# A change to a kernel

A Trainium2 kernel in Tile. Each change is traced through the code before it is run; then its result is given, and at the end why.

## The inputs

From the reference program:

~~~python
D_MODEL = 1024
BATCH = 1
SEQ = 512
DEPTH = 2
GRID_W = 64
CTX_LEN = 256
N_EVEN = (DEPTH + 1) // 2
N_ODD = DEPTH // 2
H_A = 4
DK_A = 128
DV_A = 128
H_B = 4
DK_B = 64
DV_B = 128
CONV_W = 3
CHUNK = 32
MIX_W = H_A * DV_A + H_B * DV_B
N_HEADS_C = 8
N_KV_C = 2
GROUP_C = N_HEADS_C // N_KV_C
HEAD_DIM = 128
AXIS_DIM = HEAD_DIM // 2
Q_BLOCK = 128
ROPE_THETA = 10000.0
D_QKV_C = (N_HEADS_C + 2 * N_KV_C) * HEAD_DIM
D_FF = ((8 * D_MODEL // 3 + 255) // 256) * 256
AB_SPLIT = (H_A * DK_A, H_A * DV_A, H_A * DV_A, H_A * DK_A, H_A * DK_A,
            2 * H_B * DK_B, H_B * DV_B, H_B * DV_B, 4 * H_B)
D_AB_IN = sum(AB_SPLIT)
kernel_name = "hybrid_hgrn2_mlstm_gqa_prefix_dit"
_drawn_inputs = setup_inputs
def setup_inputs(seed: int = 0) -> dict:
    key = jax.random.key(seed)
    ks = jax.random.split(key, 20)
    f32 = jnp.float32
    def nrm(k, shape, s):
        return jax.random.normal(k, shape, f32) * s
    ig_b = nrm(ks[11], (N_EVEN, 2, H_B), 0.01)
    fg_b = jnp.linspace(3.0, 6.0, H_B, dtype=f32) + nrm(ks[12], (N_EVEN, 2, H_B), 0.01)
    return {
        "x": nrm(ks[0], (BATCH, SEQ, D_MODEL), 1.0),
        "c": nrm(ks[1], (BATCH, D_MODEL), 1.0),
        "ctx": nrm(ks[2], (BATCH, CTX_LEN, D_MODEL), 1.0),
        "c_ctx": nrm(ks[3], (D_MODEL,), 1.0),
        "ada_w": nrm(ks[4], (DEPTH, D_MODEL, 6 * D_MODEL), 0.5 * D_MODEL ** -0.5),
        "ada_b": nrm(ks[5], (DEPTH, 6 * D_MODEL), 0.02),
        "norm_g": 1.0 + nrm(ks[6], (DEPTH, 4, D_MODEL), 0.02),
        "ffn_w_in": nrm(ks[7], (DEPTH, D_MODEL, 2 * D_FF), D_MODEL ** -0.5),
        "ffn_w_out": nrm(ks[8], (DEPTH, D_FF, D_MODEL), D_FF ** -0.5),
        "ab_w_in": nrm(ks[9], (N_EVEN, D_MODEL, D_AB_IN), D_MODEL ** -0.5),
        "ab_conv": nrm(ks[10], (N_EVEN, CONV_W, 2 * H_B * DK_B), CONV_W ** -0.5),
        "ab_gate_b": jnp.stack([ig_b, fg_b], axis=2).reshape(N_EVEN, 4, H_B),
        "hgrn_lb": nrm(ks[13], (2, DEPTH + 1, H_A * DK_A), 0.1),
        "ab_out_g": 1.0 + nrm(ks[14], (N_EVEN, MIX_W), 0.02),
        "ab_w_out": nrm(ks[15], (N_EVEN, MIX_W, D_MODEL), MIX_W ** -0.5),
        "attn_w_qkv": nrm(ks[16], (N_ODD, D_MODEL, D_QKV_C), D_MODEL ** -0.5),
        "attn_qk_g": 1.0 + nrm(ks[17], (N_ODD, 2, HEAD_DIM), 0.02),
        "attn_w_out": nrm(ks[18], (N_ODD, N_HEADS_C * HEAD_DIM, D_MODEL), (N_HEADS_C * HEAD_DIM) ** -0.5),
    }
def setup_inputs(seed=0):
    import zlib
    import numpy as np
    out = dict(_drawn_inputs(seed))
    spreads = {}
    factors = {'norm_g': 2.846, 'hgrn_lb': 5.124, 'ab_out_g': 8.0, 'attn_qk_g': 8.0}
    for name, (base, spread) in spreads.items():
        noise = np.random.default_rng([zlib.crc32(name.encode()), seed]).standard_normal(out[name].shape)
        drawn = base * np.exp(spread * noise) if base else spread * noise
        out[name] = __import__('jax').numpy.asarray(drawn.astype(out[name].dtype))
    for name, factor in factors.items():
        out[name] = (out[name] * factor).astype(out[name].dtype)
    return out
~~~

## The kernel

This version passes the check below. Parts that the changes do not touch are left out, as marked.

~~~python
from contextlib import ExitStack
import numpy as np
import concourse.bass as bass
import concourse.tile as tile
from concourse import mybir
from concourse._compat import with_exitstack
F32 = mybir.dt.float32
F32R = mybir.dt.float32r
BF16 = mybir.dt.bfloat16
I32 = mybir.dt.int32
AF = mybir.ActivationFunctionType
ALU = mybir.AluOpType
AX = mybir.AxisListType
PSUM = bass.MemoryType.PSUM
DRAM = bass.MemoryType.DRAM
P = 128
D = 1024
KD = D // P
CTX = 256
LAT = 512
T = CTX + LAT
NT = T // P
DFF = 2816
NF = DFF // P
EPS = 1e-6
WB = 6
RB = 3
EB = 3
NPJ = 10
NT3 = 9
GRID_W = 64
STEPS = (1, 1, 2, 3, 4)
L1D = 2
QB = 3
PRB = 3
# ... lines 36 to 55 stand in the diff
    c[:, C_RST:C_RST + T] = (np.arange(T) % 32 != 0)[None, :]
    pos = np.arange(LAT)
    inv = np.power(np.float32(10000.0), -np.arange(0, 64, 2, dtype=np.float32) / np.float32(64)).astype(np.float32)
    ang = np.stack([(pos // GRID_W).astype(np.float32)[:, None] * inv,
                    (pos % GRID_W).astype(np.float32)[:, None] * inv], axis=1)
    cos, sin = np.cos(ang), np.sin(ang)
    cosf = np.concatenate([cos, cos], axis=-1).reshape(LAT, P)
    sinf = np.concatenate([-sin, sin], axis=-1).reshape(LAT, P)
    rope = np.stack([cosf, sinf], axis=0).astype(np.float32)
    return c, rope
SB = 1
SA = (0, 0)
SC = 3
SD = 2
L1E = 3
PI = 3
FB = "3sTSTsTSTT" + "aasAASbsbBSBccCC" * 3 + "aaAAbbBBccCC"
A0 = (2, 2, 2)
A1 = (3, 3, 2)
A2 = (2, 1, 2)
ND = 2
VL, QF, OT = 3, 3, (0, 7, 9, 11)
YC = 704
HALVES = ((slice(0, 512),) * 2, (slice(512, 1024),) * 2)
class Net:
    def __init__(self, ctx, tc, ins, out, dbg=None):
        self.ctx, self.tc, self.nc = ctx, tc, tc.nc
        self.i, self.out = ins, out
        self.dbg_out = dbg or {}
        self.n = 0
    def nm(self, s):
        self.n += 1
        return f"{s}_{self.n}"
    def dbg(self, name, ap, sl=None):
        if name in self.dbg_out:
            dst = self.dbg_out[name]
            self.nc.sync.dma_start(dst if sl is None else dst[sl], ap)
    def pool(self, ctx, name, bufs=1, space=None):
        kw = {"reuse_waits": "tile"} if space is None else {"space": space}
        return ctx.enter_context(self.tc.tile_pool(name=name, bufs=bufs, **kw))
    def psa(self):
        return self.ps_a.tile([P, 1024], F32, tag="psa", name=self.nm("psa"))
    def psb(self):
        return self.ps_b.tile([P, 512], F32, tag="psb", name=self.nm("psb"))
    def psc(self):
        return self.ps_c.tile([P, 512], F32, tag="psc", name=self.nm("psc"))
    def wload(self, src, m, n):
        raw = self.wpool.tile([P, m, n], F32, tag="raw", name=self.nm("raw"), bufs=RB)
        self.nc.sync.dma_start(raw, src)
        return raw
    def wsplit(self, dst_pool, tag, src, m, n, scale=None, bufs=None, raw=None):
        nc = self.nc
        if raw is None:
            raw = self.wload(src, m, n)
# ... lines 110 to 120 left out
    def w_main(self, src, m, n, scale=None):
        return self.wsplit(self.wpool, "w", src, m, n, scale, bufs=WB)
    def w_ext(self, src, m, n, scale=None):
        return self.wsplit(self.xpool, "wx", src, m, n, scale, bufs=self.xbufs)
    def w_more(self, src, m, n, scale=None):
        return self.wsplit(self.ypool, "wy", src, m, n, scale, bufs=2)
# ... lines 127 to 129 left out
    def proj_t(self, ps, wh, wl, hh, hl, segs=SEG, nk=KD):
        mm = self.nc.tensor.matmul
        if len(segs) > 1 and max(n for _, _, n in segs) == 256:
            for sg in segs:
                self.proj_t(ps, wh, wl, hh, hl, (sg,), nk)
            return
        for k in range(nk):
            for st, movs in ((wh, (hh, hl)), (wl, (hh,))):
                for mi, mv in enumerate(movs):
                    first = k == 0 and st is wh and mi == 0
                    last = k == nk - 1 and st is wl
                    for o, t0, n in segs:
                        mm(ps[:, o:o + n], st[:, k, :], mv[:, k, t0:t0 + n], start=first, stop=last)
# ... lines 143 to 145 left out
    def proj_n(self, ws, hT, pair):
        mm = self.nc.tensor.matmul
        ps = self.psa()
        hh, hl = hT
        for t in range(2):
            o = ps[:, t * 512:t * 512 + 256]
            t0 = (2 * pair + t) * P
            for k in range(KD):
                wh, wl = ws[k // 4]
                for j, (a, b) in enumerate(((hh, wh), (hh, wl), (hl, wh))):
# ... lines 156 to 194 left out
    def constants(self):
        nc, work = self.nc, self.work
        self.cst = work.tile([P, C_W - P], F32, tag="cst", name="cst", bufs=1)
# ... lines 198 to 200 left out
        nc.sync.dma_start(self.cst, self.i["cst"][:, P:C_W])
        st = self.wpool.tile([P, 1024], F32, tag="raw", name="cst2", bufs=RB)
        nc.sync.dma_start(st[:, 0:C_ALL - C_W], self.i["cst"][:, C_W:])
        r = 0
        for ap, n in ((self.i["hgrn_lb"].rearrange("d j (h p) -> (d j h) p", p=P), 24),
                      (self.i["ab_conv"].rearrange("e w (b p) -> (e w b) p", p=P), 12),
                      (self.i["ab_out_g"].rearrange("e (k p) -> (e k) p", p=P), 8)):
            nc.sync.dma_start(st[r:r + n, 512:512 + P], ap)
            r += n
        ps = self.psb()
        nc.tensor.transpose(ps[:, :r], st[:r, 512:512 + P], self.ident[:r, :r])
        nc.vector.tensor_copy(self.par[:, 80:80 + r], ps[:, :r])
        nc.vector.tensor_copy(self.ident_r, self.ident)
        for d, c in enumerate((C_NF, C_NR)):
            nc.vector.tensor_copy(self.neg_r[d], st[:, c - C_W:c - C_W + P])
        nc.vector.tensor_copy(self.i2_r, st[:, C_I2 - C_W:C_I2 - C_W + 64])
        for n in range(4):
            r0 = C_I2 - C_W + 32 * (n // 2) + 2 * (n % 2)
            nc.vector.tensor_copy(self.selp[:, n, :].rearrange("p (h c) -> p h c", h=2),
                                  st[:, r0:r0 + 2].unsqueeze(2).broadcast_to([P, 2, 64]))
    def params(self):
        nc = self.nc
        ps = self.psb()
# ... lines 224 to 253 left out
    def ada(self, l, kind, acc=None):
# ... lines 255 to 296 left out
        pt = self.psb()
# ... lines 298 to 309 left out
    def gate_tile(self, pool, l, which, v):
        g = pool.tile([P, D], F32, tag="G", name=self.nm("G"), bufs=1)
        self.nc.gpsimd.dma_start(g, self.gates[(l, which)][v:v + 1, :].broadcast_to([P, D]))
        return g
    def new_h(self):
        h = self.hpool.tile([P, KD, T], F32R, tag="h", name=self.nm("hh"), bufs=2)
        l = self.hpool.tile([P, KD, T], F32R, tag="h", name=self.nm("hl"), bufs=2)
        return h, l
    def modulate_pair(self, l, kind, pair, xn, hT, c0=None, keep=None, k2s=range(KD // 2)):
# ... lines 319 to 321 left out
        hh, hl = hT
        for k2 in k2s:
            ps = self.psb()
# ... lines 325 to 329 left out
            ks = slice(2 * k2, 2 * k2 + 2)
# ... lines 331 to 336 left out
            if keep is None:
                ho, lo = hh[:, ks, c0:c0 + 256], hl[:, ks, c0:c0 + 256]
# ... lines 339 to 347 left out
    def begin(self, opool, pool, res):
# ... lines 349 to 351 left out
        self.hT = hh, hl = self.new_h()
        raw = opool.tile([P, NT, D], F32, tag="oall", name="xraw", bufs=1)
        self.prow = self.wpool.tile([P, 1024], F32, tag="raw", name="prow", bufs=RB)
        for r, name in enumerate(("c", "c_ctx")):
            nc.gpsimd.dma_start(self.prow[8 * r:8 * r + 8, 0:P], self.i[name].rearrange(
                "o (k p) -> (o k) p" if r == 0 else "(k p) -> k p", p=P))
        nc.scalar.dma_start(self.ident, self.i["cst"][:, C_ID:C_ID + P])
        nc.gpsimd.dma_start(self.prow[0:64, P:2 * P], self.i["norm_g"].rearrange("l i (k p) -> (l i k) p", p=P))
        nc.gpsimd.dma_start(self.prow[64:80, P:2 * P], self.i["ada_b"][0, 0:2 * D].rearrange("(k p) -> k p", p=P))
        for i in range(NT):
            nc.sync.dma_start(raw[:, i, :], self.x_rows(i))
        rooms = [lambda: self.t3("ada0", (P, 3, 256))] * 9 + [lambda: self.v4("ada0", (P, 3, 256))] * 4
        rooms += [lambda d=d: self.work.tile([P, 3, 256], F32, tag=f"at{d}", name=self.nm("ada0"), bufs=1) for d in range(2)]
# ... lines 365 to 381 left out
        for i in range(NT):
# ... lines 383 to 391 left out
        with ExitStack() as cx:
            self.behind(cx, [cv.ins])
            ps = self.psb()
# ... lines 395 to 401 left out
        xt = [pool.tile([P, T], F32, tag="pj", name=self.nm("xt"), bufs=self.npj) for _ in range(KD)]
# ... lines 403 to 410 left out
        def modulate(k):
            t = xt[k]
            for v, sl in ((1, slice(0, CTX)), (0, slice(CTX, T))):
                nc.vector.tensor_scalar(t[:, sl], t[:, sl], self.ab[:, 0, 0, v, k:k + 1], self.ab[:, 0, 1, v, k:k + 1],
                                        ALU.mult, ALU.add)
            ca = nc.scalar.copy(hh[:, k, :], t)
            cv = nc.vector.tensor_tensor(hl[:, k, :], t, hh[:, k, :].bitcast(F32), ALU.subtract)
            self.begun = [ca.ins, cv.ins]
        last = None
        for what in FB:
            with ExitStack() as cx:
                self.behind(cx, [last] if last else [])
                if what == "3":
                    pa = [self.psa()[:, ALL] for _ in range(2)]
                    pt = [self.psb()[:, :384] for _ in range(2)]
                    for i in range(NT):
# ... lines 427 to 432 left out
                    nc.vector.tensor_copy(xt[2][:, 384:T], pt[1])
                    wsplit(0, [])
                elif what == "T":
                    k = 3 + n["T"]
                    pt = [self.psb()[:, :384] for _ in range(2)]
                    for i in range(NT):
                        last = turn(pt[i // 3][:, i % 3 * P:i % 3 * P + P], k, i)
                    nc.scalar.copy(xt[k][:, 0:384], pt[0])
                    nc.vector.tensor_copy(xt[k][:, 384:T], pt[1])
# ... lines 442 to 451 left out
                elif what == "S":
# ... lines 453 to 456 left out
                    for q in range(2):
# ... lines 458 to 460 left out
                        else:
                            nc.vector.scalar_tensor_tensor(
                                self.ab[:, 0, 0, :, k], o[q], b0[:, KD + k:KD + k + 1],
                                self.par[:, 16 + k:17 + k].broadcast_to([P, 2]), ALU.add, ALU.mult)
# ... lines 465 to 470 left out
                else:
# ... lines 472 to 474 left out
                    if d not in z:
                        z[d] = [self.psb()[:, 0:w] for _, _, w in self.SEG] if d == 2 else self.psa()
                    wh, wl = early[d]
                    for j, (st, mv) in enumerate(((wh, hl),) if lo else ((wh, hh), (wl, hh))):
                        for q, (o, t0, w) in enumerate(self.SEG):
                            dst = z[d][q] if d == 2 else z[d][:, o:o + w]
                            last = mm(dst, st[:, k, :], mv[:, k, t0:t0 + w], start=k == 0 and j == 0 and not lo,
# ... lines 482 to 484 left out
        with ExitStack() as cx:
# ... lines 486 to 489 left out
            for q, (_, t0, w) in enumerate(self.SEG):
# ... lines 491 to 499 left out
    def pj(self, n, shape=(P, T), dt=F32):
        return self.work.tile(list(shape), dt, tag="pj", name=self.nm(n), bufs=self.npj)
    def t3(self, n, shape=(P, T), dt=F32):
# ... lines 503 to 520 left out
    def project_v(self, c0, g, dst):
        ws = self.natural_w(self.i["ab_w_in"][0], c0 + g * 256)
        for pair in range(3):
            ps = self.proj_n(ws, self.hT, pair)
            for hh in range(2):
                self.nc.scalar.copy(dst(pair, 2 * g + hh), ps[:, :, hh * P:(hh + 1) * P])
# ... lines 527 to 536 left out
    def norm_head(self, head):
        nc = self.nc
        o = self.oall[:, :, head * P:(head + 1) * P]
        sq = self.t3("sq", (P, NT, P))
        nc.scalar.activation(sq, o, AF.Square, scale=float(P) ** -0.5)
        ms = self.small.tile([P, NT], F32, tag="ms6", name=self.nm("ms6"), bufs=2)
        nc.vector.tensor_reduce(ms, sq, AX.X, ALU.add)
        r = self.rstd(ms, NT)
        nc.vector.tensor_tensor(o, o, r.unsqueeze(2).broadcast_to([P, NT, P]), ALU.mult)
    def hgrn_scan(self, h, pr):
        nc = self.nc
        q = pr["q"]
        rst = self.cst[:, C_RST - P:C_RST - P + T]
        t3 = self.t3
        keep = {}
        for d in range(2):
# ... lines 553 to 565 left out
            nc.vector.tensor_tensor(bm.rearrange("p (c t) -> p c t", t=32), bv,
                                    bv[:, :, mid:mid + 1].broadcast_to([P, 24, 32]), ALU.subtract)
            qe1 = t3("qe1")
            nc.scalar.activation(qe1, bm, AF.Exp)
            nc.vector.tensor_tensor(qe1, qe1, q, ALU.mult)
            ke1 = bm
            nc.scalar.activation(ke1, bm, AF.Exp, scale=-1.0)
            nc.vector.scalar_tensor_tensor(ke1, sn, oml, ke1, ALU.mult, ALU.mult)
            qe2 = t3("qe2")
            nc.scalar.activation(qe2, b, AF.Exp)
            dec = self.small.tile([P, 24], F32, tag="dec", name=self.nm("dec"), bufs=2)
            nc.vector.tensor_copy(dec, qe2.rearrange("p (c t) -> p c t", t=32)[:, :, last])
            nc.vector.tensor_tensor(qe2, qe2, q, ALU.mult)
            ke2 = t3("ke2")
            nc.vector.tensor_tensor(ke2.rearrange("p (c t) -> p c t", t=32),
                                    bv[:, :, last:last + 1].broadcast_to([P, 24, 32]), bv, ALU.subtract)
            nc.scalar.activation(ke2, ke2, AF.Exp)
            nc.vector.scalar_tensor_tensor(ke2, sn, oml, ke2, ALU.mult, ALU.mult)
            dv = dec.rearrange("p (i c) -> p i c", c=4)
            pre = self.small.tile([P, NT, 4], F32, tag="pre", name=self.nm("pre"), bufs=2)
            suf = self.small.tile([P, NT, 4], F32, tag="suf", name=self.nm("suf"), bufs=2)
            s64 = self.small.tile([P, NT, 4], F32, tag="s64", name=self.nm("s64"), bufs=2)
            dt = self.small.tile([P, NT], F32, tag="dt", name=self.nm("dt"), bufs=2)
            nc.gpsimd.memset(pre, 1.0)
            nc.gpsimd.memset(suf, 1.0)
            nc.gpsimd.memset(s64, 1.0)
            nc.vector.tensor_copy(s64[:, :, 0], dv[:, :, 1])
            nc.vector.tensor_copy(s64[:, :, 3], dv[:, :, 2])
            nc.vector.tensor_copy(pre[:, :, 1], dv[:, :, 0])
            nc.vector.tensor_copy(suf[:, :, 2], dv[:, :, 3])
            nc.vector.tensor_tensor(pre[:, :, 2], dv[:, :, 0], dv[:, :, 1], ALU.mult)
            nc.vector.tensor_tensor(suf[:, :, 1], dv[:, :, 3], dv[:, :, 2], ALU.mult)
            nc.vector.tensor_tensor(pre[:, :, 3], pre[:, :, 2], dv[:, :, 2], ALU.mult)
            nc.vector.tensor_tensor(suf[:, :, 0], suf[:, :, 1], dv[:, :, 1], ALU.mult)
            nc.vector.tensor_tensor(dt, pre[:, :, 3], dv[:, :, 3], ALU.mult)
            sq, sk = (pre, suf) if d == 0 else (suf, pre)
            def c32(ap):
                return ap.rearrange("p (c t) -> p c t", t=32)
            def bc(s):
                return s.rearrange("p i c -> p (i c)").unsqueeze(2).broadcast_to([P, 24, 32])
            q128 = t3("q128")
            nc.vector.tensor_tensor(c32(q128), c32(qe2), bc(sq), ALU.mult)
            k128 = b
            nc.vector.tensor_tensor(c32(k128), c32(ke2), bc(sk), ALU.mult)
            qh, kh = (2, 0) if d == 0 else (0, 2)
            qk64 = t3("qk64", (P, 2, NT, 64))
            q64, k64 = qk64[:, 0], qk64[:, 1]
            for dst, src, c in ((q64, qe2, qh), (k64, ke2, kh)):
                nc.vector.tensor_tensor(
                    dst.rearrange("p i (c t) -> p i c t", t=32),
                    src.rearrange("p (i c t) -> p i c t", c=4, t=32)[:, :, c:c + 2, :],
                    s64[:, :, c:c + 2].unsqueeze(3).broadcast_to([P, NT, 2, 32]), ALU.mult)
            yield
            kn = t3("kn")
            for g in range(2):
                pk = self.psb()
                for j in range(3):
                    i = 3 * g + j
                    nc.tensor.transpose(pk[:, j * P:(j + 1) * P], k128[:, i * P:(i + 1) * P], self.ident)
                nc.scalar.copy(kn[:, g * 384:(g + 1) * 384], pk[:, :384])
            order = [0, 1, 2, 3, 4, 5] if d == 0 else [1, 0, 5, 4, 3, 2]
            st = t3("st", (P, NT, P))
            va = self.va[h]
            for g in range(2):
                pu = self.psb()
                for n in range(3 * g, min(3 * g + 3, 5)):
                    i = order[n]
                    u = pu[:, (n - 3 * g) * P:(n - 3 * g + 1) * P]
                    nc.tensor.matmul(u, kn[:, i * P:(i + 1) * P], va[:, i, :], start=True, stop=True)
                for n in range(3 * g, min(3 * g + 3, 5)):
                    i = order[n]
                    u = pu[:, (n - 3 * g) * P:(n - 3 * g + 1) * P]
                    if n == 0:
                        nc.vector.tensor_copy(st[:, order[1], :], u)
                    else:
# ... lines 641 to 666 stand in the diff
        nc.vector.tensor_tensor(ats, self.at[0].rearrange("p i t -> p (i t)"),
                                self.at[1].rearrange("p i t -> p (i t)"), ALU.add)
        for g in range(2):
            po = self.psb()
            for j in range(3):
                i = 3 * g + j
                seq = [(ats[:, i * P:(i + 1) * P], self.va[h][:, i, :])]
                for d in range(2):
                    if i != (0, 1)[d]:
                        q128, st = keep[d]
                        seq.append((q128[:, i * P:(i + 1) * P], st[:, i, :]))
                for n, (a, v) in enumerate(seq):
                    nc.tensor.matmul(po[:, j * P:(j + 1) * P], a, v, start=n == 0, stop=n == len(seq) - 1)
            nc.scalar.copy(self.oall[:, 3 * g:3 * g + 3, h * P:(h + 1) * P],
                           po[:, :384].rearrange("p (j t) -> p j t", t=P))
    def mixer0(self, opool, pr):
        nc = self.nc
        self.oall = opool.tile([P, NT, D], F32, tag="oall", name="oall", bufs=1)
        self.at = []
        for d in range(2):
            t = self.work.tile([P, NT, P], F32, tag=f"at{d}", name=f"at{d}", bufs=1)
            with ExitStack() as cx:
                self.behind(cx, self.begun)
                nc.vector.memset(t, 0.0)
            self.at.append(t)
        bg = self.background((0, 2), (0, 3), (0, 4))
        self.va, self.vb = {}, {}
        def v_group(c0, g, store, width):
            for h in (2 * g, 2 * g + 1):
                store[h] = self.v4("v", (P, NT, width))
                if width > P:
                    nc.gpsimd.memset(store[h][:, :, P:width], 1.0)
            self.project_v(c0, g, lambda pair, h: store[h][:, 2 * pair:2 * pair + 2, 0:P])
        with ExitStack() as cx:
            self.behind(cx, self.begun)
            v_group(512, 0, self.va, P)
        for h in range(4):
            nx = {}
            dense = self.hgrn_proj(h + 1, nx) if h < 3 else iter(())
            for _ in self.hgrn_scan(h, pr):
                next(dense, None)
            for _ in dense:
                pass
            self.steps(bg, STEPS[0])
            pr = nx
            if h == 0:
                v_group(512, 1, self.va, P)
        self.mlstm_gates()
        self.qk = [None] * 4
        for p in range(2):
            for b in (p, 2 + p):
                self.qk[b] = self.mlstm_qk(b)
                self.steps(bg, STEPS[1])
            v_group(3072, p, self.vb, 129)
# ... lines 721 to 739 left out
    def steps(self, gen, n):
        for _ in range(n):
            if next(gen, self) is self:
                break
    def mlstm_gates(self):
# ... lines 745 to 753 left out
        for g, o in enumerate((0, 64, 32, 96)):
# ... lines 755 to 760 left out
        def row(n, parts=64):
            return self.t3(n, (parts, T))
# ... lines 763 to 772 left out
        f, r = slice(0, 32), slice(32, 64)
# ... lines 774 to 776 left out
        nc.vector.tensor_tensor_scan(m[r, CTX:T][:, ::-1], lf[r, CTX:T][:, ::-1], ig[r, CTX:T][:, ::-1],
# ... lines 778 to 781 left out
        for i in range(NT):
            s = slice(i * P, (i + 1) * P)
# ... lines 784 to 786 left out
        def sm(n):
            return self.small.tile([64, NT], F32, tag=n, name=self.nm(n), bufs=1)
# ... lines 789 to 803 left out
        self.gnat = self.small.tile([P, NT, 2, 2, 4], F32, tag="gnat", name="gnat", bufs=1)
        for g in range(2):
            pt = self.psb()
# ... lines 807 to 814 left out
        def stack(n, src, width=T):
            s = self.pj(n, (P, width), F32R)
            nc.scalar.copy(s[0:64, :], src)
            nc.vector.tensor_tensor(s[64:128, :], src, s[0:64, :].bitcast(F32), ALU.subtract)
# ... lines 819 to 821 left out
        mpb = mp.unsqueeze(2).broadcast_to([64, NT, P])
# ... lines 823 to 831 left out
        nc.vector.tensor_tensor(wk[:, 6:6 + T].rearrange("p (i t) -> p i t", t=P),
                                cf[0:64, :].rearrange("p (i t) -> p i t", t=P),
                                bm.unsqueeze(2).broadcast_to([64, NT, P]), ALU.add)
        nc.scalar.activation(wk, wk, AF.Exp)
        self.wkst = stack("wkst", wk, 262 + LAT)
    def mlstm_qk(self, blk):
        nc = self.nc
        ps = self.proj_chunk(2560 + blk * P)
        z = self.t3("z", (P, T + 4))
        for c in (0, 257, 258, 771):
            nc.vector.memset(z[:, c:c + 1], 0.0)
        nc.scalar.copy(z[:, 1:257], ps[:, 256:512])
        nc.scalar.copy(z[:, 259:771], ps[:, 512:1024])
        y = self.t3("y", (P, T + 4))
        def wc(w):
            return self.par[:, 104 + w * 4 + blk:105 + w * 4 + blk]
        n = T + 2
        nc.vector.tensor_scalar(y[:, 0:n], z[:, 0:n], wc(0), None, ALU.mult)
        nc.vector.scalar_tensor_tensor(y[:, 0:n], z[:, 1:n + 1], wc(1), y[:, 0:n], ALU.mult, ALU.add)
        nc.vector.scalar_tensor_tensor(y[:, 0:n], z[:, 2:n + 2], wc(2), y[:, 0:n], ALU.mult, ALU.add)
        nc.scalar.activation(z[:, 0:n], y[:, 0:n], AF.Sigmoid)
        out = []
        for hh in range(2 if blk < 2 else 1):
            dst = self.pj("qk")
            rows = slice(0, P)
            sc = 1.0
            if blk < 2:
                rows, sc = slice(64 * hh, 64 * hh + 64), 0.125
                nc.gpsimd.memset(dst[64 - 64 * hh:128 - 64 * hh, :], 0.0)
            nc.vector.scalar_tensor_tensor(dst[rows, 0:CTX], y[rows, 0:CTX], sc, z[rows, 0:CTX], ALU.mult, ALU.mult)
            nc.vector.scalar_tensor_tensor(dst[rows, CTX:T], y[rows, 258:n], sc, z[rows, 258:n], ALU.mult, ALU.mult)
            out.append(dst)
        return out if blk < 2 else out[0]
    def mlstm_pair(self, p):
        nc = self.nc
        q, k = self.qk[p], self.qk[2 + p]
        state = {}
        for d in range(2):
            sel = self.selp[:, 2 * d + p, :]
            qs = [self.t3("qs") for _ in range(2)]
            ks = self.t3("ks")
            dec = self.small.tile([P, NT], F32, tag="mdec", name=self.nm("mdec"), bufs=2)
            for g in range(2):
                pw = self.psb()
                cs = slice(g * 384, (g + 1) * 384)
                nc.tensor.matmul(pw[:, :384], sel, self.wist[:, cs], start=True, stop=True)
                for hh in range(2):
                    nc.vector.tensor_tensor(qs[hh][:, cs], q[hh][:, cs], pw[:, :384], ALU.mult)
            kn = self.t3("kn")
            for g in range(2):
                pk = self.psb()
                a, n = (0, 390) if g == 0 else (390, 384)
                nc.tensor.matmul(pk[:, :n], sel, self.wkst[:, a:a + n], start=True, stop=True)
                if g == 0:
                    nc.vector.tensor_copy(dec, pk[:, 0:6])
                cs = slice(g * 384, (g + 1) * 384)
                nc.vector.tensor_tensor(ks[:, cs], k[:, cs], pk[:, n - 384:n], ALU.mult)
                pt = self.psb()
                for j in range(3):
                    i = 3 * g + j
                    nc.tensor.transpose(pt[:, j * P:(j + 1) * P], ks[:, i * P:(i + 1) * P], self.ident)
# ... lines 893 to 915 stand in the diff
            for g in range(2):
                cs = slice(g * 384, (g + 1) * 384)
                pp = self.psb()
                for j in range(3):
                    i = 3 * g + j
                    s = slice(i * P, (i + 1) * P)
                    nc.tensor.matmul(pp[:, j * P:(j + 1) * P], k[:, s], q[hh][:, s], start=True, stop=True)
                for d in range(2):
                    r = 32 * d + h
                    sel = self.i2_r[:, r:r + 1].broadcast_to([P, P])
                    pe = self.psb()
                    nc.tensor.matmul(pe[:, :384], sel, self.rst[:, cs], start=True, stop=False)
                    nc.tensor.matmul(pe[:, :384].rearrange("p (j t) -> p j t", t=P), self.ident_r,
                                     self.neg_r[d].unsqueeze(1).broadcast_to([P, 3, P]), start=False, stop=True)
                    et = self.small.tile([P, 384], F32, tag="et", name=self.nm("et"), bufs=EB)
                    for j in range(3):
                        nc.scalar.activation(et[:, j * P:(j + 1) * P], pe[:, j * P:(j + 1) * P], AF.Exp,
                                             bias=self.gnat[:, 3 * g + j, 0, d, h:h + 1])
                    nc.vector.tensor_tensor(et, et, pp[:, :384], ALU.mult)
                    qs, st = state[d]
                    po = self.psb()
                    for j in range(3):
                        i = 3 * g + j
                        o = po[:, j * 129:(j + 1) * 129]
                        has = i != (0, 1)[d]
                        nc.tensor.matmul(o, et[:, j * P:(j + 1) * P], self.vb[h][:, i, :], start=True, stop=not has)
                        if has:
                            nc.tensor.matmul(o, qs[hh][:, i * P:(i + 1) * P], st[:, i, :], start=False, stop=True)
                    ov = po[:, :387].rearrange("p (j t) -> p j t", t=129)
                    dn = self.small.tile([P, 3], F32, tag="dn", name=self.nm("dn"), bufs=3)
                    nc.scalar.activation(dn, ov[:, :, 128], AF.Abs)
                    nc.vector.tensor_tensor(dn, dn, self.gnat[:, 3 * g:3 * g + 3, 1, d, h], ALU.max)
                    nc.vector.reciprocal(dn, dn)
                    dst = self.oall[:, 3 * g:3 * g + 3, 512 + h * P:512 + (h + 1) * P]
                    dnb = dn.unsqueeze(2).broadcast_to([P, 3, P])
                    if d == 0:
                        nc.vector.tensor_tensor(dst, ov[:, :, 0:128], dnb, ALU.mult)
                    else:
                        tmp = self.small.tile([P, 3, P], F32, tag="et", name=self.nm("otmp"), bufs=EB)
                        nc.vector.tensor_tensor(tmp, ov[:, :, 0:128], dnb, ALU.mult)
                        nc.vector.tensor_tensor(dst, dst, tmp, ALU.add)
    def residual(self, y, x1, res, G, pool, spill=None, yg=None, eng=None, junk="junk", late=False):
        nc = self.nc
        junk = pool.tile([P, D], BF16, tag=junk, name=self.nm("junk"), bufs=1)
        r = self.row_rstd(y, junk)
        yg = x1 if yg is None else yg
        cut = D if eng is None else eng
        nc.vector.tensor_tensor(yg[:, 0:cut], y[:, 0:cut], G[:, 0:cut], ALU.mult)
        if cut < D:
            nc.gpsimd.tensor_tensor(yg[:, cut:], y[:, cut:], G[:, cut:], ALU.mult)
        def end(before=None):
# ... lines 967 to 980 left out
    def deferred(self, n=1):
        for _ in range(n):
# ... lines 983 to 990 left out
    def mixer0_out(self, pool):
# ... lines 992 to 994 left out
        for k in range(KD):
            src = self.i["ab_w_out"][0, k * P:(k + 1) * P, :].unsqueeze(1)
            og = self.par[:, 116 + k:117 + k]
            w.append((self.w_main if k < 3 else self.w_ext)(src, 1, D, og))
        def transposed(i):
# ... lines 1000 to 1002 left out
            for h2 in range(2):
                pt = self.psb()
                for j in range(4):
                    k = 4 * h2 + j
                    nc.tensor.transpose(pt[:, j * P:(j + 1) * P], o[:, k * P:(k + 1) * P], self.ident)
                v = pt.rearrange("p (j t) -> p j t", t=P)
                nc.scalar.copy(oh[:, 4 * h2:4 * h2 + 4, :], v)
                nc.vector.tensor_tensor(ol[:, 4 * h2:4 * h2 + 4, :], v, oh[:, 4 * h2:4 * h2 + 4, :].bitcast(F32),
# ... lines 1011 to 1015 left out
        for i in range(NT):
            (oh, ol), nxt = nxt, transposed(i + 1) if i + 1 < NT else None
# ... lines 1018 to 1034 left out
    def out_mm(self, y, ops, halves=HALVES):
        mm = self.nc.tensor.matmul
        n = len(ops)
        for k, (ah, al, wh, wl) in enumerate(ops):
            for st, mvs in ((ah, (wh, wl)), (al, (wh,))):
                for mi, mv in enumerate(mvs):
                    first = k == 0 and st is ah and mi == 0
                    last = k == n - 1 and st is al
                    for s, o in halves:
                        mm(y[:, o], st, mv[:, s], start=first, stop=last)
    def last_tile(self, ops, ya, res, G, pool, dst):
        nc = self.nc
        yg = [self.small.tile([P, 512], F32, tag="et", name=self.nm("yg"), bufs=EB) for _ in range(2)]
        junk = pool.tile([P, D], BF16, tag="fsg", name=self.nm("junk"), bufs=1)
        ms = self.small.tile([P, 2], F32, tag="ms2", name="ms2", bufs=1)
        for hf in range(2):
            s = slice(hf * 512, (hf + 1) * 512)
            y = self.psb()
            self.out_mm(y, ops, ((s, slice(0, 512)),))
# ... lines 1054 to 1059 left out
        for hf in range(2):
            s = slice(hf * 512, (hf + 1) * 512)
            nc.vector.scalar_tensor_tensor(ya[:, s], yg[hf], r, res[:, s], ALU.mult, ALU.add)
            (nc.scalar if hf else nc.sync).dma_start(dst[:, s], ya[:, s])
    def ffn0_in(self, hT, pool, bg):
        nc = self.nc
        mm = nc.tensor.matmul
        hh, hl = hT
        win = self.i["ffn_w_in"][0]
        H = 3 * P
        self.gd = [self.dram.tile([P, 2, T], F32, name=f"gd{b}") for b in range(NF // 2)]
# ... lines 1071 to 1082 left out
        def room():
            return pool.tile([P, T], F32, tag="g", name=self.nm("g"), bufs=3)
# ... lines 1085 to 1093 left out
        for c in range(ND):
            pg = [self.psa() for _ in range(2)]
            for o, pr in ((256, (0, 1)), (512, (1, 2)), (768, (2, 3))) if c == 0 else ((256, (0, 1)), (512, (1, 3))):
                w = 256 * (pr[1] - pr[0])
                for n in range(2):
                    wh, wl = ahead[c, n]
                    dst = pg[n][:, o:o + w].rearrange("p (i s t) -> p i s t", s=2, t=P)
                    for k in range(KD):
                        for j, (a, b) in enumerate(((wh, hv[0]), (wh, hv[1]), (wl, hv[0]))):
# ... lines 1103 to 1116 left out
        for _ in prep:
            pass
        tt = T4
        b = {"11": (hh[:, 0:4, 0:H], hl[:, 0:4, 0:H]), "21": (hh[:, 4:8, 0:H], hl[:, 4:8, 0:H]),
             "22": (hh[:, 4:8, H:T], hl[:, 4:8, H:T])}
        def product(dst, w, x, first):
            (wh, wl), (xh, xl) = w, x
            for k in range(4):
                for j, (s, v) in enumerate(((wh, xh), (wh, xl), (wl, xh))):
# ... lines 1126 to 1129 left out
        for c in range(ND, NF):
# ... lines 1131 to 1133 left out
            pa, pb = self.psa(), self.psb()
            A, C, B = pa[:, 0:H], pa[:, 512:512 + H], pb[:, 0:H]
            q1 = pool.tile([P, H], F32, tag="q1", name=self.nm("q1"), bufs=2)
            e5, d = (self.small.tile([P, H], F32, tag="et", name=self.nm("ed"), bufs=EB) for _ in range(2))
# ... lines 1138 to 1152 left out
            nc.scalar.activation(sg[:, H:T], d, AF.Silu)
            product(A, w["s2"], tt[2], False)
            tt_op(u[:, H:T], A, e5, ALU.subtract)
# ... lines 1156 to 1162 left out
    def token_sums(self, room, pool):
        nc = self.nc
        m = self.oall.rearrange("p i d -> p (i d)").rearrange("p (i k s t) -> p i k s t", k=KD, s=2, t=P)
        out = [[pool.tile([P, 4, 3 * P], F32R, tag="tt", name=self.nm("tt"), bufs=8) for _ in range(2)] for _ in range(4)]
        for j in range(2):
            ks = slice(2 * j, 2 * j + 2)
            def block(k0, s):
                return m[:, :, k0 + 2 * j:k0 + 2 * j + 2, s, :]
# ... lines 1171 to 1178 left out
            x1, v1 = make(block(0, 0), block(0, 1), ALU.subtract)
            x2, v2 = make(block(4, 1), v1, ALU.add)
            keep(0, x1)
            x3, _ = make(block(0, 1), block(4, 1), ALU.subtract)
            keep(1, x2)
            x4, _ = make(block(4, 0), v2, ALU.subtract)
# ... lines 1185 to 1187 left out
    def ffn0_prep(self, c, pool, W):
# ... lines 1189 to 1191 left out
        def pair(mk, n):
            return [mk(n) for _ in range(2)]
# ... lines 1194 to 1224 left out
    def ffn0_out(self, pool, h1, bg):
# ... lines 1226 to 1232 left out
        def prep(n):
            half, b = blocks[n]
            if n == 0:
                gr = self.wpool.tile([P, 2, H], F32, tag="raw", name=self.nm("gr"), bufs=RB)
                gh, gl = (self.wpool.tile([P, 2, H], F32R, tag="w", name=self.nm("gh"), bufs=WB) for _ in range(2))
            else:
                gr = pool.tile([P, 2, H], F32, tag="gr", name=self.nm("gr"), bufs=2)
                gh, gl = (pool.tile([P, 2, H], F32R, tag="gt", name=self.nm("gh"), bufs=6) for _ in range(2))
# ... lines 1241 to 1243 left out
            w = [(self.w_ext if j and n else self.w_main)(wout[c * P:(c + 1) * P, :].unsqueeze(1), 1, D)
                 for j, c in enumerate((2 * b, 2 * b + 1))]
# ... lines 1246 to 1271 left out
        for n, (half, b) in enumerate(blocks):
            if b == 0:
                tiles = [self.psa(), self.psa()]
                ys = [[t[:, 0:512], t[:, 512:1024]] for t in tiles] + [[self.psb() for _ in range(2)]]
# ... lines 1276 to 1282 left out
            for ti in range(3):
                for j in range(2):
                    s = slice(ti * P, (ti + 1) * P)
                    (wh, wl), ah, al = w[j], gh[:, j, s], gl[:, j, s]
                    for st, mvs in ((ah, (wh, wl)), (al, (wh,))):
                        for mi, mv in enumerate(mvs):
                            for hf in range(2):
                                mm(ys[ti][hf], st, mv[:, 0, hf * 512:(hf + 1) * 512],
                                   start=b == 0 and j == 0 and st is ah and mi == 0, stop=b == NF // 2 - 1 and j == 1 and st is al)
# ... lines 1292 to 1295 left out
    def ffn(self, l, hT, tiles, pool, emit, yacc, bg=iter(())):
        nc = self.nc
        lat_only = len(tiles) == 4
        if lat_only:
            segs, sl, toff = ((0, 0, 512),), slice(0, 512), -2
# ... lines 1301 to 1316 left out
        def products(bi, gt, wo):
# ... lines 1318 to 1320 left out
            for ti, i in enumerate(tiles):
                s = slice((i + toff) * P, (i + toff + 1) * P)
# ... lines 1323 to 1352 left out
        early = {c: [ps for _, ps in x] for c, x in early.items()}
        for bi, blk in enumerate(blocks):
            gt = []
            wo = []
            for c in blk:
                if c in early:
                    pg = early.pop(c)
                else:
                    pg = []
                    for n, (w, ps) in enumerate(halves(c)):
# ... lines 1363 to 1373 left out
                wo.append(self.w_ext(wout[c * P:(c + 1) * P, :].unsqueeze(1), 1, D))
# ... lines 1375 to 1378 left out
    def rope_tables(self, pool, qpool):
# ... lines 1380 to 1390 left out
        for w in range(2):
# ... lines 1392 to 1394 left out
            nc.vector.tensor_tensor(cg, rp[:, 0], g[:, w, :].unsqueeze(1).broadcast_to([P, 4, P]), ALU.mult)
            nc.vector.tensor_tensor(sg, rp[:, 1], gs[:, w, :].unsqueeze(1).broadcast_to([P, 4, P]), ALU.mult)
# ... lines 1397 to 1400 left out
    def qk_norm(self, ps, pool, early):
# ... lines 1402 to 1410 left out
        if early:
            nc.vector.tensor_tensor(qn, qn, r.unsqueeze(2).broadcast_to([P, 4, P]), ALU.mult)
            return qn
        qn = pool.tile([P, 4, P], F32, tag="qn", name=self.nm("qn"), bufs=QB)
        for t in range(2):
            nc.vector.tensor_tensor(qn[:, 2 * t:2 * t + 2, :], ps[:, t, :].rearrange("p (h d) -> p h d", d=P),
                                    r[:, 2 * t:2 * t + 2].unsqueeze(2).broadcast_to([P, 2, P]), ALU.mult)
        return qn
    def rope(self, qn, w, ti):
# ... lines 1420 to 1422 left out
        src = qn.rearrange("p (t h) (a s c) -> p t h a s c", t=2, s=2, c=32)
        dst = rot.rearrange("p (t h) (a s c) -> p t h a s c", t=2, s=2, c=32)
        for t in range(2):
            st = sg[:, ti + t, :].rearrange("p (a s c) -> p a s c", s=2, c=32)
            for s in range(2):
                nc.vector.tensor_tensor(dst[:, t, :, :, s, :], src[:, t, :, :, 1 - s, :],
                                        st[:, :, s, :].unsqueeze(1).broadcast_to([P, 2, 2, 32]), ALU.mult)
        q4 = qn.rearrange("p (t h) d -> p t h d", t=2)
        nc.vector.tensor_tensor(q4, q4, cg[:, ti:ti + 2, :].unsqueeze(2).broadcast_to([P, 2, 2, P]), ALU.mult)
        nc.vector.tensor_tensor(qn, qn, rot, ALU.add)
    def to_t(self, src, dh, dl, h0, c0):
        nc = self.nc
        pt = self.psb()
        for t in range(2):
            for h in range(2):
                nc.tensor.transpose(pt[:, h * 256 + t * P:h * 256 + (t + 1) * P], src[:, 2 * t + h, :], self.ident)
# ... lines 1439 to 1442 left out
    def mixer1(self, hT, qpool):
# ... lines 1444 to 1447 left out
        with ExitStack() as cx:
            kp = self.pool(cx, "kvp")
            kh = kp.tile([P, 2, T], F32R, tag="kh", name="kh", bufs=1)
            kl = kp.tile([P, 2, T], F32R, tag="kl", name="kl", bufs=1)
            vh = kp.tile([P, NT, 256], F32R, tag="vh", name="vh", bufs=1)
            vl = kp.tile([P, NT, 256], F32R, tag="vl", name="vl", bufs=1)
            tp = self.pool(cx, "l1q")
            ws = {}
            def unit(kind, c0, pair):
# ... lines 1457 to 1467 left out
                if pair == 0:
                    nc.vector.tensor_tensor(qn, qn, self.qkg[:, 1, :].unsqueeze(1).broadcast_to([P, 4, P]), ALU.mult)
# ... lines 1470 to 1475 left out
            with ExitStack() as cy:
# ... lines 1477 to 1481 left out
                nc.sync.dma_start(self.qkg, self.i["attn_qk_g"].rearrange("e w p -> e (w p)").broadcast_to(
# ... lines 1483 to 1497 left out
    def attend(self, qh, ql, kh, kl, vh, vl, other):
        nc = self.nc
        mm = nc.tensor.matmul
        with ExitStack() as cx:
            tp = self.pool(cx, "l1a")
            def scores(h, qt):
                kv = h // 4
                qs = slice(qt * P, (qt + 1) * P)
                s = self.psa()
                for st, mvs in ((qh, (kh, kl)), (ql, (kh,))):
                    for mi, mv in enumerate(mvs):
                        for o, t0, n in self.SEG:
                            mm(s[:, o:o + n], st[:, h, qs], mv[:, kv, t0:t0 + n],
                               start=st is qh and mi == 0, stop=st is ql)
                mx = self.small.tile([P, 1], F32, tag="mx", name=self.nm("mx"), bufs=3)
                nc.vector.tensor_reduce(mx, s[:, ALL], AX.X, ALU.max, negate=True)
                pr = tp.tile([P, T], F32, tag="pr", name=self.nm("pr"), bufs=PRB)
# ... lines 1515 to 1519 left out
            def turned(pr, pth, ptl, q2):
                for half in range(2):
                    tpz = self.psb()
# ... lines 1523 to 1530 left out
            def mix(h, qp, pth, ptl):
                kv = h // 4
                po = self.psc()
                vs = slice(kv * P, (kv + 1) * P)
                for st_ in range(NT):
                    for n, (a, b) in enumerate(((vh, pth), (vh, ptl), (vl, pth))):
                        mm(po[:, :256], a[:, st_, vs], b[:, st_, :], start=st_ == 0 and n == 0,
                           stop=st_ == NT - 1 and n == 2)
                cs = slice(qp * 256, (qp + 1) * 256)
# ... lines 1540 to 1542 left out
            for h in range(8):
                for qp in range(2):
                    pth = tp.tile([P, NT, 256], F32R, tag="pt", name=self.nm("pth"), bufs=4)
                    ptl = tp.tile([P, NT, 256], F32R, tag="pt", name=self.nm("ptl"), bufs=4)
# ... lines 1547 to 1561 left out
    def mixer1_out(self, oT, pool, hT):
        nc = self.nc
        oh, ol = oT
        hh, hl = hT
        G = self.gate_tile(pool, 1, 1, 0)
        w = []
        for k in range(KD):
            src = self.i["attn_w_out"][0, k * P:(k + 1) * P, :].unsqueeze(1)
            w.append((self.w_main if k < 3 else self.w_more if k == 3 else self.w_ext)(src, 1, D))
        xn = {}
        for i in range(2, NT):
            s = slice((i - 2) * P, (i - 1) * P)
# ... lines 1574 to 1582 left out
            if i % 2 == 1:
                self.after(A2[i // 2], lambda i=i: self.modulate_pair(1, 2, i // 2, [xn[i - 1], xn[i]], (hh, hl),
                                                             c0=(i // 2 - 1) * 256))
        self.deferred(2)
    def run(self):
# ... lines 1588 to 1591 left out
        self.x1 = [self.dram.tile([P, D], F32, name=f"x1_{i}") for i in range(NT)]
        self.x2 = [self.dram.tile([P, D], F32, name=f"x2_{i}") for i in range(NT)]
        with ExitStack() as m0:
# ... lines 1595 to 1614 left out
            for i in range(NT):
# ... lines 1616 to 1630 left out
        with ExitStack() as m6:
# ... lines 1632 to 1634 left out
            hh = self.hpool.tile([P, KD, LAT], F32R, tag="h", name="h1h", bufs=2)
            hl = self.hpool.tile([P, KD, LAT], F32R, tag="h", name="h1l", bufs=2)
            with ExitStack() as m8:
                op = self.pool(m8, "out1")
                self.xpool, self.xbufs = op, 8
                self.mixer1_out(oT, op, (hh, hl))
        with ExitStack() as m7:
# ... lines 1642 to 1646 left out
            self.ffn(1, (hh, hl), range(2, NT), op, emit1, yacc)
# ... lines 1648 to 1653 left out
def kernel(**inputs):
# ... lines 1655 to 1658 left out
    cst, rope = shape_constants()
    given = {name: np.ascontiguousarray(inputs[name]) for name in _INS}
    given["cst"] = cst
# ... lines 1662 to 1670 left out
~~~

## The check

Each version is built for the chip and then run in the instruction-level simulator with its race detector on. The run must end, and the outputs must be finite and agree with the reference within bounds. A version can fail by a data race, a semaphore race, a deadlock, NaN or inf, wrong values, a read of memory that it has not written, or a refusal by the build. The simulator fills memory that was never written with NaN and refuses most reads of bytes that still belong to an earlier tile. Tile gives a tile its slot at its first write; tiles of one tag take their slots in the order in which the code first writes them, while other ready work may be reordered; a deadlock over slots is found when the kernel is built. The race detector takes semaphore waits and drains, with what follows from them, as order. Queue order serves between TensorE's matmuls and transposes, except in the row-tile case below; on another engine it does not order a compute instruction's write after an earlier compute instruction's read, whatever the distance. It also counts as data races, when nothing orders them, two engines on one PSUM bank and 32-partition quadrant, reads included; two matmuls from different row tiles of one tiling mode into one bank and quadrant; and two Pool instructions in which different Q7 cores both read or both write the same 16 partitions, the cores being counted from each operand's start partition. A wait on an engine's compute instruction covers its earlier compute instructions. Most reads of SBUF or PSUM bytes last written under another tensor's name are refused, padding included.

## Change 1, to the kernel above

~~~diff
--- before.py
+++ after.py
@@ -36,20 +36,17 @@
 TD = 3
 MD = 4
 ALL = slice(256, 1024)
-C_ID, C_MF, C_MR, C_DF, C_DR, C_RST = 0, 128, 256, 384, 512, 640
-C_W = 640 + T
+C_ID, C_MF, C_MR, C_RST = 0, 128, 256, 384
+C_W = 384 + T
 C_NF, C_NR, C_I2 = C_W, C_W + 128, C_W + 256
 C_ALL = C_I2 + 64
 def shape_constants():
     s = np.arange(P)[:, None]
     t = np.arange(P)[None, :]
-    same = (s // 32) == (t // 32)
     c = np.zeros((P, C_ALL), np.float32)
     c[:, C_ID:C_ID + P] = s == t
     c[:, C_MF:C_MF + P] = s <= t
     c[:, C_MR:C_MR + P] = s >= t
-    c[:, C_DF:C_DF + P] = same & (s <= t)
-    c[:, C_DR:C_DR + P] = same & (s >= t)
     c[:, C_NF:C_NF + P] = np.where(s <= t, 0.0, -1e30)
     c[:, C_NR:C_NR + P] = np.where(s >= t, 0.0, -1e30)
     c[:, C_I2:C_I2 + 64] = (s % 64) == np.arange(64)[None, :]
@@ -641,26 +638,29 @@
                         nc.vector.scalar_tensor_tensor(st[:, order[n + 1], :], st[:, i, :], dt[:, i:i + 1], u,
                                                        ALU.mult, ALU.add)
             at = self.at[d]
-            full, diag = ((C_MF, C_DF) if d == 0 else (C_MR, C_DR))
-            srow, tcol = (0, 64) if d == 0 else (64, 0)
+            pw = [self.psb() for _ in range(2)]
+            rows = (0, 1) if d == 0 else (2, 3)
+            def block(i, s, t, n, k, q):
+                c = i % 3 * P
+                nc.tensor.matmul(pw[i // 3][32 * s:32 * s + 32, c + 32 * t:c + 32 * t + n], k, q, start=True, stop=True)
+            def chunk(x, i, c, n=32):
+                return x[:, i * P + 32 * c:i * P + 32 * c + n]
+            for i in range(NT):
+                for s in range(4):
+                    t, w = (s - s % 2, 64) if s % 2 != d else (s, 32)
+                    block(i, s, t, w, chunk(ke1, i, s), chunk(qe1, i, t, w))
+                for n, s in enumerate(rows):
+                    block(i, s, 2 - rows[0], 64, k64[:, i, 32 * n:32 * n + 32], q64[:, i, :])
+                    s, t = 2 * n + d, 2 * n + 1 - d
+                    block(i, s, t, 32, chunk(ke2, i, s), chunk(qe2, i, t))
+            mask = C_MF if d == 0 else C_MR
             for g in range(2):
-                px, py = self.psb(), self.psb()
-                for j in range(3):
-                    i = 3 * g + j
-                    nc.tensor.matmul(px[:, j * P:(j + 1) * P], ke2[:, i * P:(i + 1) * P],
-                                     qe2[:, i * P:(i + 1) * P], start=True, stop=True)
-                for j in range(3):
-                    i = 3 * g + j
-                    nc.tensor.matmul(px[srow:srow + 64, j * P + tcol:j * P + tcol + 64], k64[:, i, :],
-                                     q64[:, i, :], start=True, stop=True)
-                for j in range(3):
-                    i = 3 * g + j
-                    nc.tensor.matmul(py[:, j * P:(j + 1) * P], ke1[:, i * P:(i + 1) * P],
-                                     qe1[:, i * P:(i + 1) * P], start=True, stop=True)
-                for m, src in ((full, px), (diag, py)):
-                    mk = self.cst[:, m - P:m].bitcast(I32).unsqueeze(1).broadcast_to([P, 3, P])
-                    nc.vector.copy_predicated(at[:, 3 * g:3 * g + 3, :], mk,
-                                              src[:, :384].rearrange("p (j t) -> p j t", t=P))
+                for h2 in range(2):
+                    r = slice(64 * h2, 64 * h2 + 64)
+                    c = r if h2 != d else slice(0, P)
+                    mk = self.cst[r, mask - P:mask][:, c].bitcast(I32).unsqueeze(1).broadcast_to([64, 3, c.stop - c.start])
+                    nc.vector.copy_predicated(at[r, 3 * g:3 * g + 3, c], mk,
+                                              pw[g][r, :384].rearrange("p (j t) -> p j t", t=P)[:, :, c])
             keep[d] = (q128, st)
         yield
         ats = t3("ats")
@@ -893,23 +893,19 @@
                 nc.scalar.copy(kn[:, cs], pt[:, :384])
             order = [0, 1, 2, 3, 4, 5] if d == 0 else [1, 0, 5, 4, 3, 2]
             st = self.t3("mst", (P, NT, 129))
-            for g in range(2):
-                pu = self.psb()
-                ns = range(3 * g, min(3 * g + 3, 5))
-                for n in ns:
-                    i = order[n]
-                    for hh in range(2):
-                        nc.tensor.matmul(pu[64 * hh:64 * hh + 64, (n - 3 * g) * 129:(n - 3 * g + 1) * 129],
-                                         kn[:, i * P + 64 * hh:i * P + 64 * hh + 64],
-                                         self.vb[2 * p + hh][:, i, :], start=True, stop=True)
-                for n in ns:
-                    i, nx = order[n], order[n + 1]
-                    u = pu[:, (n - 3 * g) * 129:(n - 3 * g + 1) * 129]
-                    if n == 0:
-                        nc.vector.tensor_copy(st[:, nx, :], u)
-                    else:
-                        nc.vector.scalar_tensor_tensor(st[:, nx, :], st[:, i, :], dec[:, i:i + 1], u,
-                                                       ALU.mult, ALU.add)
+            pu = [self.psb() for _ in range(2)]
+            def part(n):
+                return pu[n // 3][:, n % 3 * 129:n % 3 * 129 + 129]
+            for n in range(5):
+                i = order[n]
+                for hh in range(2):
+                    nc.tensor.matmul(part(n)[64 * hh:64 * hh + 64, :], kn[:, i * P + 64 * hh:i * P + 64 * hh + 64],
+                                     self.vb[2 * p + hh][:, i, :], start=True, stop=True)
+            nc.vector.tensor_copy(st[:, order[1], :], part(0))
+            for n in range(1, 5):
+                i = order[n]
+                nc.vector.scalar_tensor_tensor(st[:, order[n + 1], :], st[:, i, :], dec[:, i:i + 1], part(n),
+                                               ALU.mult, ALU.add)
             state[d] = (qs, st)
         for hh in range(2):
             h = 2 * p + hh
~~~

### Trace

1. The hunks in order.
- Constants: `C_DF` and `C_DR` go; `C_RST` moves from 640 to 384, `C_W` from 1408 to 1152; `C_NF`, `C_NR`, `C_I2` and `C_ALL` follow. The tile `cst` narrows to 1024 columns.
- `hgrn_scan`: `px`, `py` give way to `pw`, two `psb` tiles, filled by 32-row matmuls through `block`; four `copy_predicated` per direction write `at[d]` by 64-partition halves.
- `mlstm_pair`: both `pu` tiles of tag `psb` are taken first, all ten matmuls are issued, then the recurrence on `st` runs.

2. Constants. `self.cst` is loaded from `[:, P:C_W]`, so the masks sit at 0:128 (`C_MF`) and 128:256 (`C_MR`), and `rst` at 256:1024. The staging width `C_ALL - C_W` stays 320, and its readers use `c - C_W`. Every printed use is symbolic; `C_DF` and `C_DR` had their printed readers only in the removed block.

3. Writes into `pw` for d = 0. Blocks are named (s, t), 32 partitions by 32 columns, inside tile i at column `c = i % 3 * P` (0, 128, 256 in `pw[0]` for i = 0..2, the same in `pw[1]` for i = 3..5). The line is `t, w = (s - s % 2, 64) if s % 2 != d else (s, 32)`.
- s = 0: (0,0). s = 1: (1,0), (1,1). s = 2: (2,2). s = 3: (3,2), (3,3).
- `rows = (0, 1)`, the `k64` blocks start at t = 2 with width 64: (0,2), (0,3), (1,2), (1,3).
- `s, t = 2 * n + d, 2 * n + 1 - d`: (0,1) and (2,3) from `ke2`, `qe2`.
The largest column is 256 + 128 = 384, inside the bank.

4. Does the copy read an unwritten block for d = 0? With h2 = 0, `c = slice(0, P)`: rows 0:64, all columns, blocks (0,0..3) and (1,0..3), all in the list of step 3. With h2 = 1, `c = r`: blocks (2,2), (2,3), (3,2), (3,3), also all written. The blocks (2,0), (2,1), (3,0), (3,1) are never written and never read.

5. The same for d = 1. s = 0: (0,0), (0,1). s = 1: (1,1). s = 2: (2,2), (2,3). s = 3: (3,3). `rows = (2, 3)`, t = 0, width 64: (2,0), (2,1), (3,0), (3,1). The `ke2` blocks: (1,0), (3,2). h2 = 0 reads columns 0:64 of rows 0:64, four blocks, all written; h2 = 1 reads all columns of rows 64:128, eight blocks, all written. No block is written twice in either direction.

6. Values. The old code took diagonal blocks from `ke1`·`qe1`, the far 64×64 corner from `k64`·`q64` at (`srow`, `tcol`), and the rest of the triangle from `ke2`·`qe2`. For d = 0 that rest is (0,1) and (2,3); for d = 1 it is (1,0) and (3,2). Both match steps 3 and 5. `k64` holds chunks `kh`, `kh + 1`, that is 0,1 for d = 0 and 2,3 for d = 1, so `k64[:, i, 32 * n:32 * n + 32]` is chunk `rows[n]`. `q64` holds chunks 2,3 or 0,1, which equals `2 - rows[0]`. The mask slice `self.cst[r, mask - P:mask][:, c]` uses the same r and c as source and destination. Elements of `at` outside the mask keep the 0.0 of the `memset` in `mixer0`, and each head rewrites the same masked set.

7. Can the filler blocks, such as (1,0) for d = 0, overflow? They multiply `ke1` of one chunk by `qe1` of its neighbour, each an exponential taken about its own chunk's `mid`. The removed matmul into `py` formed the full 128×128 product of `ke1` and `qe1`, which contains exactly these entries, and the copy read it whole. The new set is a subset, and the mask is 0 there, so no new large value arises.

8. Do the many `start=True` matmuls in one bank spoil each other? The Trainium skill, page "PSUM — Partial Sum Buffer", states that a first matmul clears the written-bits of its bank and quadrants, leaves the data, and overwrites its own output. Every `block` call has `start=True, stop=True`, so nothing accumulates and the earlier blocks keep their data.

9. Tile positions. Each stationary operand is [128, 32] from partition 0, and outputs start at partitions 0, 32, 64, 96. The Trainium skill, page "TensorE: Matmul & The Clock Gate", takes the row tile from the operands' start partition and the column tile from the output's, at 0/32/64/96. All blocks share row tile 0, so the rule on different row tiles does not apply and queue order serves between them. Partition 96 is a listed position, though new in the printed code.

10. Engines on the banks. TensorE writes `pw[g]`, and only VectorE reads it. Tile serializes two engines on one bank of a tensor, so the copies from `pw[0]` follow its 24 matmuls. In each `copy_predicated` the destination, mask and source all start at `64 * h2`, so the SBUF operands share a start partition, and only one input is in PSUM. The write to `at[d]` follows the previous head's read for `ats` on the same engine; both accesses are traced on one tile, so Tile places that wait as before. The waits removed with the old block were those on `px` and `py`, which no longer exist.

11. Slots of `psb` in the scan. The old loop held `px` and `py` together: `px` was read only after both were filled in code order. Now `pw[0]` is first written at i = 0 and `pw[1]` at i = 3; the release of `pw[0]` needs only its own matmuls and copies. At most two are live, and four allocations per direction become two. The `bufs` of `ps_b` stands in lines left out. `ke1`, `qe1`, `ke2`, `qe2`, `qk64` had to live until the score matmuls before, and their span is unchanged.

12. The `mlstm_pair` hunk. `part(n)` gives `pu[0]` columns 0:129, 129:258, 258:387 for n = 0..2 and `pu[1]` columns 0:129, 129:258 for n = 3, 4, the old offsets `(n - 3 * g) * 129`. Both halves hh = 0, 1 write 64 partitions each, so all 128 partitions of each part are written before VectorE reads them. For d = 0 the recurrence writes `st` 1, 2, 3, 4, 5; for d = 1 it writes 0, 5, 4, 3, 2, each reading the entry written one step earlier, and Tile orders that read after the write. The unwritten entry, i = d, is skipped by `has`. The readers of `pu[0]` (n = 0..2) do not depend on `pu[1]`, so no slot cycle forms.

13. Weighing. No unwritten read, wrong block, race or slot cycle was found. The riskiest new access is the read of `pw[g][r, :384]` over partly filled banks; it is closed by `c = r if h2 != d else slice(0, P)` together with the 64-wide filler from `t, w = (s - s % 2, 64)`. A smaller risk is a refusal of an output at partition 96, which step 9 finds legal. The forecast is a pass.

Verdict before the run: it passes the check (chance of passing: 85 in 100).

### Result

The version passed the check. It also gave the right result on a Trainium2 chip.

## Why change 1 passed

A near version read memory that it had not written, or went out of bounds:

~~~text
RuntimeError: Attempt to read data for psum tensor psb_144_981 (id: 38) accessed memory that's potentially conflicting with
  - psb_140_963 (line 96, id: 35)
~~~

From that version to this one:

~~~diff
--- before.py
+++ after.py
@@ -644,9 +644,10 @@
                 c = i % 3 * P
                 nc.tensor.matmul(pw[i // 3][32 * s:32 * s + 32, c + 32 * t:c + 32 * t + n], k, q, start=True, stop=True)
-            def chunk(x, i, c):
-                return x[:, i * P + 32 * c:i * P + 32 * c + 32]
+            def chunk(x, i, c, n=32):
+                return x[:, i * P + 32 * c:i * P + 32 * c + n]
             for i in range(NT):
                 for s in range(4):
-                    block(i, s, s, 32, chunk(ke1, i, s), chunk(qe1, i, s))
+                    t, w = (s - s % 2, 64) if s % 2 != d else (s, 32)
+                    block(i, s, t, w, chunk(ke1, i, s), chunk(qe1, i, t, w))
                 for n, s in enumerate(rows):
                     block(i, s, 2 - rows[0], 64, k64[:, i, 32 * n:32 * n + 32], q64[:, i, :])
@@ -654,8 +655,11 @@
                     block(i, s, t, 32, chunk(ke2, i, s), chunk(qe2, i, t))
             mask = C_MF if d == 0 else C_MR
-            mk = self.cst[:, mask - P:mask].bitcast(I32).unsqueeze(1).broadcast_to([P, 3, P])
             for g in range(2):
-                nc.vector.copy_predicated(at[:, 3 * g:3 * g + 3, :], mk,
-                                          pw[g][:, :384].rearrange("p (j t) -> p j t", t=P))
+                for h2 in range(2):
+                    r = slice(64 * h2, 64 * h2 + 64)
+                    c = r if h2 != d else slice(0, P)
+                    mk = self.cst[r, mask - P:mask][:, c].bitcast(I32).unsqueeze(1).broadcast_to([64, 3, c.stop - c.start])
+                    nc.vector.copy_predicated(at[r, 3 * g:3 * g + 3, c], mk,
+                                              pw[g][r, :384].rearrange("p (j t) -> p j t", t=P)[:, :, c])
             keep[d] = (q128, st)
         yield
~~~

The exposed place is the read of the score banks `pw[g]`, which the 32-row `block` matmuls fill only in part. Each 128×128 tile has 16 blocks of 32×32, and the triangle needs 10: four diagonal, four from `k64`·`q64`, two from `ke2`·`qe2`.

The near version wrote those 10 and read `pw[g][:, :384]` whole, so 6 blocks per tile still held an earlier tile's bytes. Its message says so: a read of `psb_144_981` met memory belonging to `psb_140_963`, both of tag `psb`. The message does not name the reading instruction; its line 96 stands with the earlier tile and, after the three removed lines, is the `tile` call in `psb`. Among the lines that differ from the passing version, only the whole-tile `copy_predicated` reads a `psb` tile. The rule comes from the check and the message: most reads of bytes that still belong to an earlier tile are refused, this one included. The mask was 0 on those 6 blocks and did not excuse the read.

Two lines close it. `c = r if h2 != d else slice(0, P)` drops the 64×64 corner outside the triangle, 4 blocks. `t, w = (s - s % 2, 64) if s % 2 != d else (s, 32)` writes the other 2: (1,0) and (3,2) for d = 0, (0,1) and (2,3) for d = 1. That gives 12 written and 12 read. The old code was covered by full 128×128 matmuls into `px` and `py`. The near version on a chip: not run.

The trace in hindsight. Steps 3 to 5 decided it: the recount gives 12 blocks written and the same 12 read per tile in each direction, and step 13 named the two lines that the near version lacked. The passing build and the chip run settle the doubt of step 9 about an output at partition 96. Step 11 rested on the `bufs` of `ps_b` in left-out lines; the build found no slot deadlock. Step 7 took the `mid` reference from partly left-out lines, but its subset argument needs only the removed `py` matmul. Step 2 covered printed readers only.

To carry over. When a full-tile matmul into PSUM is replaced by block matmuls, list the blocks written and the blocks that the reader's access pattern covers, for each direction. A zero mask in `copy_predicated` does not excuse an unwritten block in the simulator's check.
